# A change to a kernel

A Trainium2 kernel in raw Bass for eight cores. Each change is traced through the code before it is run; then its result is given, and at the end why.

## The inputs

From the reference program:

~~~python
D_MODEL = 1024
BATCH = 8
SEQ = 8192
DEPTH = 1
EPS = 1e-6
D_FF = 2816
A_WIDTH = 1024
A_GROUPS = 8
A_GROUP_DIM = A_WIDTH // A_GROUPS
A_CHUNK = 128
B_HEADS = 4
B_KEY_DIM = D_MODEL // 2
B_VAL_DIM = D_MODEL
B_HEAD_K = B_KEY_DIM // B_HEADS
B_HEAD_V = B_VAL_DIM // B_HEADS
B_GATE_RANK = 16
B_GATE_TAU = 16.0
B_CHUNK = 64
IN_SIZES = (A_WIDTH, A_WIDTH,
            B_KEY_DIM, B_KEY_DIM,
            B_VAL_DIM, B_VAL_DIM,
            B_GATE_RANK,
            2 * D_MODEL)
D_IN = sum(IN_SIZES)
kernel_name = "hybrid_gmlp_gla_macaron_block"
def setup_inputs(seed: int = 0) -> dict:
    key = jax.random.key(seed)
    ks = iter(jax.random.split(key, 32))
    L = DEPTH
    def w(shape, fan_in):
        return jax.random.normal(next(ks), shape, jnp.float32) * fan_in ** -0.5
    def gain(shape):
        return 1.0 + 0.1 * jax.random.normal(next(ks), shape, jnp.float32)
    def small(shape, scale):
        return scale * jax.random.normal(next(ks), shape, jnp.float32)
    return {
        "x": jax.random.normal(next(ks), (BATCH, SEQ, D_MODEL), jnp.float32),
        "ffn1_norm": gain((L, D_MODEL)),
        "ffn1_w_in": w((L, D_MODEL, 2 * D_FF), D_MODEL),
        "ffn1_w_out": w((L, D_FF, D_MODEL), D_FF),
        "mix_norm": gain((L, D_MODEL)),
        "w_in": w((L, D_MODEL, D_IN), D_MODEL),
        "b_gate": small((L, 2 * D_MODEL), 0.1),
        "a_ln_gain": gain((L, A_WIDTH)),
        "a_ln_bias": small((L, A_WIDTH), 0.02),
        "a_w_s": w((L, A_GROUPS, A_CHUNK, A_CHUNK), A_CHUNK),
        "a_b_s": gain((L, A_GROUPS, A_CHUNK)),
        "b_w_alpha": w((L, B_GATE_RANK, B_KEY_DIM), B_GATE_RANK),
        "b_b_alpha": small((L, B_KEY_DIM), 0.5),
        "b_head_norm": gain((L, B_HEADS, B_HEAD_V)),
        "w_proj_a": w((L, A_WIDTH, D_MODEL), A_WIDTH),
        "w_proj_b": w((L, B_VAL_DIM, D_MODEL), B_VAL_DIM),
        "w_o": w((L, D_MODEL, D_MODEL), D_MODEL),
        "ffn2_norm": gain((L, D_MODEL)),
        "ffn2_w_in": w((L, D_MODEL, 2 * D_FF), D_MODEL),
        "ffn2_w_out": w((L, D_FF, D_MODEL), D_FF),
        "final_norm": gain((D_MODEL,)),
    }
~~~

## The kernel

This version passes the check below. Parts that the changes do not touch are left out, as marked.

~~~python
import bisect
import numpy as np
from contextlib import ExitStack
import concourse.bass as bass
import concourse.mybir as mybir
from concourse.bass_utils import run_bass_kernel_spmd
F32 = mybir.dt.float32
BF16 = mybir.dt.bfloat16
AF = mybir.ActivationFunctionType
ALU = mybir.AluOpType
D = 1024
DFF = 2816
NF = DFF // 128
T = 512
# ... lines 15 to 19 left out
NRING = 5
NBANK = 8
C_U, C_VA, C_Q, C_K, C_VB, C_R, C_ALR, C_G = 0, 1024, 2048, 2560, 3072, 4096, 5120, 5136
MW_NAMES = ["u0", "u1", "va0", "va1", "q", "k", "vb0", "vb1", "r0", "r1",
            "g0", "g1", "g2", "g3", "p0", "p1", "p2", "p3", "wo0", "wo1"]
MW = {n: i for i, n in enumerate(MW_NAMES)}
class PT:
    __slots__ = ("bank", "ops", "left")
    def __init__(self):
        self.bank = None
        self.ops = []
        self.left = 0
class Op:
    __slots__ = ("eng", "fn", "deps", "idx", "signal", "sigidx", "dma", "sem", "semval",
                 "cost", "lat", "tab", "dcost", "order", "start", "end", "alloc", "pts", "prio")
class Prog:
# ... lines 36 to 41 stand in the diff
        self.rd = {}
        self.dma_cnt = {}
    def add(self, eng, fn, reads=(), writes=(), dma_sem=None, cost=100, lat=0, tab=None, dcost=0,
            alloc=(), after=(), prio=None):
        i = len(self.ops)
        deps = set(after)
        for k in reads:
# ... lines 49 to 68 left out
        op.eng, op.fn, op.deps, op.idx = eng, fn, deps, i
        op.signal, op.sigidx = False, -1
        op.dma = dma_sem is not None
        op.sem, op.semval = dma_sem, 0
        op.cost, op.lat, op.tab, op.dcost = cost, lat, tab, dcost
        op.order = -1
        op.start = op.end = 0
        op.alloc = list(alloc)
# ... lines 77 to 83 left out
    def schedule(self):
        ops = self.ops
# ... lines 86 to 94 left out
        order = {e: [] for e in self.ENGS}
# ... lines 96 to 113 left out
        head = ahead = 0
# ... lines 115 to 117 left out
        while done < n:
# ... lines 119 to 124 left out
            edge = heads[head][0] if head < len(heads) else n
            best = None
            for e in self.ENGS:
                if e in cache:
                    pick = cache[e]
                else:
                    pick = None
                    t = free[e]
                    if e == "pe":
# ... lines 134 to 141 stand in the diff
                            spare = k > 0 and j != allocs[ahead][1]
                            if k + spare > len(fb):
                                continue
                            if k:
                                s, banks = max(s, fb[k + spare - 1][0]), [b for _, b in fb[:k]]
                        if pick is None or s < pick[0]:
# ... lines 148 to 190 left out
        self.order = order
        self.seq = sorted(ops, key=lambda o: o.order)
    def finalize(self):
        ops = self.ops
# ... lines 195 to 213 left out
        seen = {e: {x: 0 for x in self.ENGS} for e in self.ENGS}
# ... lines 215 to 251 left out
    def emit(self, nc, es):
        self.finalize()
        ops = self.ops
        eng_sems = {}
        for e in self.ENGS:
            n = self.sig_cnt[e] // EPOCH + 1
            eng_sems[e] = [es.enter_context(nc.semaphore(f"e_{e}_{k}")) for k in range(n)]
        dma_sems = {name: es.enter_context(nc.semaphore(f"d_{name}")) for name in self.dma_cnt}
        block = es.enter_context(nc.Block())
        def run(engname, e):
            waited = {}
            table = None
            for op in self.order[engname]:
                need = {}
                for d in op.deps:
# ... lines 267 to 271 left out
                    else:
# ... lines 273 to 275 left out
                        sem = eng_sems[o.eng][ep]
# ... lines 277 to 287 left out
                if op.dma:
                    ins.then_inc(dma_sems[op.sem], 16)
                elif op.signal:
                    ins.then_inc(eng_sems[engname][op.sigidx // EPOCH], 1)
# ... lines 292 to 310 left out
TAB_EXP = ("exp",)
TAB_SILU = ("silu",)
# ... lines 313 to 315 left out
def build_nc(n_tok=SEQ):
    assert n_tok % T == 0
    n_pass = n_tok // T
    nc = bass.Bass("TRN2", target_bir_lowering=False, dynamic_dma_scratch_size=8192)
    P = Prog()
    es = ExitStack()
    def dram_in(name, shape):
        return nc.dram_tensor(name, list(shape), F32, kind="ExternalInput").ap()
    x_d = dram_in("x", (n_pass, 128, 8, T))
    w_src = {
# ... lines 326 to 329 left out
        "f2o": dram_in("w_f2o", (8, 128, NF * 128)),
    }
    walr_d = dram_in("walr", (128, 256))
    cols_d = dram_in("cols", (128, 96))
    wst_d = dram_in("wst", (128, 1024))
    bs_d = dram_in("bs_bc", (128, 1024))
# ... lines 336 to 347 stand in the diff
        total += g
    arena = sb("arena", (128, total * 256), F32)
    arena_b = arena[:].bitcast(BF16)
    class Buf:
        def __init__(self, start, dt, chunk, shift=0):
            self.g, self.dt, self.n = at_g[start] + shift if isinstance(start, str) else start, dt, chunk
            self.size = chunk * (4 if dt is F32 else 2) // 1024
        def ap(self, c=0, k=1):
            if self.dt is F32:
                o = self.g * 256 + c * self.n
                return arena[:, o:o + k * self.n]
            o = self.g * 512 + c * self.n
            return arena_b[:, o:o + k * self.n]
# ... lines 361 to 370 stand in the diff
    MT = Buf("mt", BF16, T)
    V = Buf("vb", BF16, 512)
    OGT = Buf("og", BF16, T)
    EE = Buf("EE", F32, T)
    OG = Buf("EE", BF16, 1024)
    AT = Buf("at", F32, T)
    SQ = Buf("sq", F32, T)
# ... lines 378 to 384 stand in the diff
    R = Buf("R", F32, 512)
    SBF = Buf("Sbf", BF16, 1024)
    RING = [Buf(at_g["ring"] + 8 * i, BF16, 4096) for i in range(NRING)]
    mask4 = sb("mask4", (128, 4, 128), BF16)
    WsTm = sb("WsTm", (128, 8, 128), BF16)
    wal4 = sb("wal4", (128, 512), BF16)
    walr = sb("walr", (128, 8, 32), BF16)
    ones_b = sb("ones_b", (128, 128), BF16)
    smask = sb("smask", (128, T), F32)
    cols = sb("cols", (128, 96), F32)
    small = sb("small", (128, 192), F32)
    ps = [es.enter_context(nc.psum_tensor(f"ps{b}", [128, 512], F32)) for b in range(NBANK)]
    CN_F1, CN_MX, CN_F2, CN_FIN, CN_BG, CN_HG = 0, 8, 16, 24, 32, 48
    CN_LG, CN_LB, CN_BA = 64, 72, 80
    eps_c = cols[:, 60:61]
# ... lines 400 to 402 left out
    negh = small[:, 20:24]
# ... lines 404 to 407 left out
    def pa(p, a=0, z=512):
        return ps[p.bank][:, a:z]
    PE_LAT = 200
    def c_act(n, k=1):
        return k * (95 + 0.833 * n)
# ... lines 413 to 417 left out
    def next_at():
        state["at"] += 1
        return state["at"] % 4
    def pe(items, reads, writes, n=512, start=True, stop=True, alloc=(), after=()):
        items = [(o, list(pp)) for o, pp in items]
        k = sum(len(pp) for _, pp in items)
        def fn(e):
            ins = None
            for o, pp in items:
                m = len(pp)
                oa = o()
                for i, (l, r) in enumerate(pp):
# ... lines 430 to 437 stand in the diff
        return P.add("pool", fn, reads, writes, cost=cost, lat=60)
    DMA_PLAIN, DMA_CAST = 1 / 330.0, 1 / 250.0
    def dma(eng, out, in_, reads, writes, sem, nbytes, cast=False, after=()):
        return P.add(eng, lambda e: e.dma_start(out=out, in_=in_), reads, writes, dma_sem=sem,
                     cost=550 if eng == "pool" else 60, dcost=nbytes * (DMA_CAST if cast else DMA_PLAIN),
                     after=after)
    bg = []
    def step(n=1):
        for _ in range(min(n, len(bg))):
            bg.pop(0)()
# ... lines 448 to 468 stand in the diff
        return RING[slot].ap()[:, 0:k * n].rearrange("p (k n) -> p k n", k=k)
    def v(fn, r, w, n=512):
        return dve(fn, r, w, n=n)
# ... lines 472 to 477 stand in the diff
        wal_st = EE.ap(3)
        wst_st = EE.ap(4, 2)
        bs_st = EE.ap(6, 2)
        k_u, k_w, k_wal, k_ws, k_bs = EE.key(1), EE.key(2), EE.key(3), EE.key(4, 2), EE.key(6, 2)
        dma("sp", u_st, umask_d, [], k_u, "c2", 65536)
        dma("sp", walr_st, walr_d, [], k_w, "c3", 131072)
# ... lines 484 to 495 stand in the diff
        def m4(e):
            ins = None
            for h in range(4):
                ins = e.tensor_copy(out=mask4[:, h, :], in_=u_st)
            return ins
        v(m4, k_u, [("mask4",)])
        def wsm(e):
            ins = None
            for g in range(8):
                ins = e.tensor_tensor(out=WsTm[:, g, :], in0=wst_st[:, g * 128:(g + 1) * 128], in1=u_st,
# ... lines 506 to 523 left out
        for part in range(3):
# ... lines 525 to 527 left out
            for half in range(2):
                pe([(lambda p=pp[half]: pa(p), [(ones_b[:], hi[:, half * 512:(half + 1) * 512])])],
                   [("ones",)] + k_hi, [pp[half]], start=part == 0, stop=part == 2,
                   alloc=[pp[half]] if part == 0 else ())
        def tabf(e):
            ins = None
            for g in range(8):
                ins = e.scalar_tensor_tensor(
                    out=TABA.ap()[:, g * 128:(g + 1) * 128], in0=pa(pp[g // 4], (g % 4) * 128, (g % 4 + 1) * 128),
                    scalar=cols[:, CN_LB + g:CN_LB + g + 1], in1=bs_st[:, g * 128:(g + 1) * 128],
# ... lines 538 to 588 stand in the diff
    def dense(p, pairs, wkeys, keys, cuts=None):
# ... lines 590 to 636 stand in the diff
            ins = None
            for kc in range(8):
                j = kc % 4
                ins = e.matmul(ps[p.bank][32 * j:32 * j + 32, :], walr[:, kc, :], H[hb].ap(kc),
                               start=kc < 4, stop=kc >= 4, tile_position=(0, 32 * j))
            return ins
        P.add("pe", fn, [("walr",)] + [k for x in HK(hb) for k in x], [p], cost=640, lat=PE_LAT, alloc=[p])
        dve(lambda e: e.tensor_copy(out=ALR.ap(), in_=pa(p)), [p], ALR.key())
    def decay_head(h, par):
        p = PT()
        pe([(lambda: pa(p), [(wal4[:, h * 128:(h + 1) * 128], ALR.ap())])], ALR.key() + [("wal4",)], [p], alloc=[p])
        i = next_at()
        act(lambda e: e.activation(out=AT.ap(i), in_=pa(p), func=AF.Exp, scale=-1.0, bias=nba[:, h:h + 1]),
            [p, ("nba",)], AT.key(i), n=620, tab=TAB_EXP)
        act(lambda e: e.activation(out=AT.ap(i), in_=AT.ap(i), func=AF.Ln, bias=one_c),
            AT.key(i) + [("cols",)], AT.key(i), n=620, tab=TAB_EXP)
        E1, E2 = EE.ap(2 * h), EE.ap(2 * h + 1)
        dve(lambda e: e.tensor_tensor_scan(out=E2, data0=smask[:], data1=AT.ap(i), initial=0.0,
                                           op0=ALU.mult, op1=ALU.add),
            [("smask",)] + AT.key(i), EE.key(2 * h + 1), n=1080)
        act(lambda e: e.activation(out=E1, in_=E2, func=AF.Exp, scale=-1.0 / 16.0),
            EE.key(2 * h + 1), EE.key(2 * h), tab=TAB_EXP)
        act(lambda e: e.activation(out=E2, in_=E2, func=AF.Exp, scale=1.0 / 16.0),
            EE.key(2 * h + 1), EE.key(2 * h + 1), tab=TAB_EXP)
        dve(lambda e: e.tensor_copy(out=dcols[par][:, 4 * h:4 * h + 4],
                                    in_=E1.rearrange("p (s n) -> p s n", s=4)[:, :, 127]),
            EE.key(2 * h), [("dcol", par, h)], n=64)
# ... lines 664 to 678 left out
    def mix_k(hb):
        slot, W = mws("k")
        for h in range(4):
# ... lines 682 to 684 left out
            if h % 2 == 1:
                P.add("sp", lambda e, h=h: e.dma_start_transpose(
                    out=KTv[:, h - 1:h + 1, :, :].rearrange("p h s n -> p (h s) n"), in_=MT.ap(3 + h, 2)),
                    MT.key(3 + h, 2), KT.key(h // 2), dma_sem=f"tk{h // 2}", cost=100, dcost=2000)
            step(1)
    def mix_q(hb):
        slot, W = mws("q")
# ... lines 692 to 741 left out
    def mix_vb(hb, par):
        sl = [mws("vb0"), mws("vb1")]
        for s in range(NSUB):
            for half in range(2):
                p = tok(*sl[half], s, hb)
                act(lambda e, s=s, half=half, p=p: e.copy(out=V.ap(2 * s + half), in_=pa(p)),
                    [p], V.key(2 * s + half))
                if half == 0:
                    scores(s)
                step(1)
            if s > 0:
                state_step(s - 1, par)
# ... lines 754 to 756 left out
        pool(lambda e: e.tensor_tensor(out=ap, in0=ap, in1=negh[:, 0:n], op=ALU.pow), keys + [("negh",)], keys,
             600 if n == 1 else 1050)
    def layer_norm(s):
        bn, mvv, _ = st(s)
        for half in range(2):
# ... lines 762 to 771 left out
        sl = [mws("va0"), mws("va1")]
# ... lines 773 to 780 left out
        sl = [mws("r0"), mws("r1")]
# ... lines 782 to 790 left out
    def out_chunk(s):
        tk = slice(s * 128, (s + 1) * 128)
        _, _, ss = st(s)
# ... lines 794 to 820 left out
        P.add("sp", lambda e: e.dma_start_transpose(out=OGTv[:, :, tk], in_=OG.ap(s)), OG.key(s), OGT.key(0, 8),
              dma_sem=f"to{s % 2}", cost=100, dcost=2000)
# ... lines 823 to 832 left out
    def mix_u(hb):
        for g in range(2):
            slot, W = mws(f"u{g}")
            for mi in range(4):
                m = 4 * g + mi
                p = feat(slot, W, mi * 128, hb)
                i = next_at()
                act(lambda e, i=i, p=p: e.activation(out=AT.ap(i), in_=pa(p), func=AF.Gelu),
                    [p], AT.key(i), tab=TAB_GELU)
                spatial(m)
                dve(lambda e, i=i, m=m: e.tensor_tensor(
# ... lines 844 to 851 stand in the diff
                m = 2 * j + jj
                tb = m % 2
                i1, i2 = next_at(), next_at()
                b1 = feat(sg, Wg, jj * 128, hb)
                act(lambda e, i1=i1, b1=b1, m=m: e.activation(
                    out=AT.ap(i1), in_=pa(b1), func=AF.Tanh, bias=bgh[:, m:m + 1], scale=0.5),
                    [b1, ("bgh",)], AT.key(i1), n=620, tab=TAB_TANH)
                b2 = feat(sg, Wg, (2 + jj) * 128, hb)
                act(lambda e, i2=i2, b2=b2, m=m: e.activation(
# ... lines 861 to 881 stand in the diff
                m = 4 * g + mi
                p = PT()
                dense(p, [(W[:, kc, mi * 128:(mi + 1) * 128], MT.ap(kc)) for kc in range(8)],
                      RING[slot].key(), [MT.key(c) for c in range(8)], (6, 7) if m < 2 else None)
                dve(lambda e, m=m, p=p: e.scalar_tensor_tensor(
# ... lines 887 to 956 stand in the diff
def _colmat(v):
    v = np.asarray(v, np.float32).reshape(-1, 128)
    return v.T
def _tiles(w, cols):
    w = w[:, cols]
    k = w.shape[0] // 128
    return w.reshape(k, 128, -1).transpose(1, 0, 2).reshape(128, -1)
def make_in_maps(inputs, n_tok=SEQ, n_cores=8):
    f = lambda k: np.ascontiguousarray(np.asarray(inputs[k], np.float32))
    n_pass = n_tok // T
    ar = np.arange
    cols = np.zeros((128, 96), np.float32)
# ... lines 969 to 975 left out
    cols[:, 61] = 1.0
    cols[:, 64:72] = _colmat(f("a_ln_gain")[0])
    cols[:, 72:80] = _colmat(f("a_ln_bias")[0])
    cols[:, 80:84] = _colmat(f("b_b_alpha")[0])
    wst = np.ascontiguousarray(f("a_w_s")[0].transpose(2, 0, 1)).reshape(128, 1024)
    bs = np.ascontiguousarray(np.broadcast_to(f("a_b_s")[0].reshape(1, 1024), (128, 1024)))
# ... lines 982 to 989 stand in the diff
    wpa, wpb, wo = f("w_proj_a")[0], f("w_proj_b")[0], f("w_o")[0]
    starts = {"u0": C_U, "u1": C_U + 512, "va0": C_VA, "va1": C_VA + 512, "q": C_Q, "k": C_K,
              "vb0": C_VB, "vb1": C_VB + 512, "r0": C_R, "r1": C_R + 512}
    mix = []
    for name in MW_NAMES:
        if name in starts:
            mix.append(_tiles(win, starts[name] + ar(512)))
        elif name[0] == "g":
            j = int(name[1])
            mix.append(_tiles(win, np.r_[C_G + 256 * j:C_G + 256 * j + 256,
                                         C_G + 1024 + 256 * j:C_G + 1024 + 256 * j + 256]))
# ... lines 1001 to 1008 stand in the diff
        "w_f1i": ffn_in(f("ffn1_w_in")[0]), "w_f1o": ffn_out(f("ffn1_w_out")[0]),
        "w_mix": np.stack(mix),
        "w_f2i": ffn_in(f("ffn2_w_in")[0]), "w_f2o": ffn_out(f("ffn2_w_out")[0]),
        "walr": np.ascontiguousarray(np.concatenate(
            [_tiles(win, C_ALR + ar(16)).reshape(128, 8, 16), np.zeros((128, 8, 16), np.float32)],
            axis=2).reshape(128, 256)),
# ... lines 1015 to 1026 left out
    return np.stack([np.asarray(y, np.float32).transpose(0, 3, 2, 1).reshape(n_tok, D) for y in ys], axis=0)
# ... lines 1028 to 1036 left out
~~~

## The check

Each version is built for the chip and then run in the instruction-level simulator with its race detector on. The run must end, and the outputs must be finite and agree with the reference within bounds. A version can fail by a data race, a semaphore race, a deadlock, NaN or inf, wrong values, a read of memory that it has not written, or a refusal by the build. The simulator fills memory that was never written with NaN and refuses most reads of bytes that still belong to an earlier tile. The race detector takes semaphore waits and drains, with what follows from them, as order. Queue order serves between TensorE's matmuls and transposes, except in the row-tile case below; on another engine it does not order a compute instruction's write after an earlier compute instruction's read, whatever the distance. It also counts as data races, when nothing orders them, two engines on one PSUM bank and 32-partition quadrant, reads included; two matmuls from different row tiles of one tiling mode into one bank and quadrant; and two Pool instructions in which different Q7 cores both read or both write the same 16 partitions, the cores being counted from each operand's start partition. A wait on an engine's compute instruction covers its earlier compute instructions. Most reads of SBUF or PSUM bytes last written under another tensor's name are refused, padding included.

## Change 1, to the kernel above

~~~diff
--- before.py
+++ after.py
@@ -36,6 +36,7 @@
     ENGS = ("pe", "act", "dve", "pool", "sp")
     SEM_NS = 90
     AHEAD = {"pe": 200, "act": 30, "dve": 30, "pool": 30, "sp": 400}
+    DMA_AHEAD = 400
     def __init__(self):
         self.ops = []
         self.lw = {}
@@ -134,8 +135,8 @@
                         fb = sorted((x, b) for b in range(NBANK) if (x := bank_time(b)) is not None)
                     cap = edge + self.AHEAD[e]
                     for pr, j in ready[e]:
-                        if pr > cap:
-                            break
+                        if pr > cap and (e != "pool" or not ops[j].dma or pr > edge + self.DMA_AHEAD):
+                            continue
                         s, banks = max(t, rt[j]), None
                         if e == "pe":
                             k = len(ops[j].alloc)
@@ -336,12 +337,13 @@
     wal_d = dram_in("wal4", (128, 512))
     umask_d = dram_in("umask", (128, 128))
     y_d = nc.dram_tensor("y", [n_pass, 128, 8, T], F32, kind="ExternalOutput").ap()
+    x2_d = nc.dram_tensor("s_x2", [128, 8, T], F32, kind="Internal").ap()
     w_scr = {k: nc.dram_tensor("s_" + k, list(v.shape), BF16, kind="Internal").ap() for k, v in w_src.items()}
     def sb(name, shape, dt):
         return es.enter_context(nc.sbuf_tensor("sb_" + name, list(shape), dt))
     layout = [("x0", 16), ("x1", 16), ("h0", 8), ("h1", 8), ("B", 22), ("u", 8), ("mt", 8), ("vb", 8),
-              ("og", 8), ("EE", 16), ("at", 8), ("sq", 8), ("acc", 2), ("sqb", 1), ("alr", 1), ("rstd", 2),
-              ("tabA", 4), ("kt", 4), ("sc", 4), ("R", 4), ("Sbf", 8), ("ring", 8 * NRING)]
+              ("og", 8), ("kt", 4), ("sc", 4), ("R", 4), ("Sbf", 8), ("tabA", 4), ("EE", 16), ("at", 8),
+              ("sq", 8), ("acc", 2), ("sqb", 1), ("alr", 1), ("rstd", 2), ("ring", 8 * NRING)]
     at_g, total = {}, 0
     for nm, g in layout:
         at_g[nm] = total
@@ -361,10 +363,13 @@
         def key(self, c=0, k=1):
             a = self.g + c * self.size
             return [("A", i) for i in range(a, a + k * self.size)]
-    X = [Buf("x0", F32, T), Buf("x1", F32, T)]
-    H = [Buf("h0", BF16, T), Buf("h1", BF16, T)]
-    Bt = Buf("B", BF16, T)
-    B2 = Buf("u", BF16, T)
+    X = [Buf("x0", F32, T), Buf("x1", F32, T), Buf("EE", F32, T)]
+    H = [Buf("h0", BF16, T), Buf("h1", BF16, T), Buf("u", BF16, T, 44)]
+    BB = [Buf("B", BF16, T), Buf("u", BF16, T), Buf("u", BF16, T, 22)]
+    XR = Buf("u", F32, T, 44)
+    WST = Buf("u", F32, 1024, 22)
+    PST = Buf("B", F32, 2048)
+    TMP = Buf("B", F32, T, 16)
     G = Buf("B", F32, 1024)
     Gh = Buf("B", F32, 512)
     U = Buf("u", BF16, T)
@@ -378,7 +383,7 @@
     ACC = Buf("acc", F32, T)
     SQB = Buf("sqb", BF16, T)
     ALR = Buf("alr", BF16, T)
-    RSTD = Buf("rstd", F32, T)
+    RS = [Buf("rstd", F32, T), Buf("tabA", F32, T), Buf("tabA", F32, T, 2)]
     TABA = Buf("tabA", F32, 1024)
     KT = Buf("kt", BF16, 1024)
     SC = Buf("sc", BF16, 512)
@@ -430,8 +435,8 @@
                     ins = e.matmul(oa, l, r, start=start and i == 0, stop=stop and i == m - 1)
             return ins
         return P.add("pe", fn, reads, writes, cost=c_mm(n, k), lat=PE_LAT, alloc=alloc, after=after)
-    def act(fn, reads, writes, n=512, k=1, tab=None, cost=None):
-        return P.add("act", fn, reads, writes, cost=cost or c_act(n, k), lat=75, tab=tab)
+    def act(fn, reads, writes, n=512, k=1, tab=None, cost=None, after=()):
+        return P.add("act", fn, reads, writes, cost=cost or c_act(n, k), lat=75, tab=tab, after=after)
     def dve(fn, reads, writes, n=512, k=1, fast=1):
         return P.add("dve", fn, reads, writes, cost=c_dve(n, k, fast), lat=90)
     def pool(fn, reads, writes, cost):
@@ -448,21 +453,63 @@
     def flush():
         step(len(bg))
     seen = set()
-    def stream(kind, j):
-        src = w_src[kind][j]
-        scr = w_scr[kind][j]
-        n = src.shape[-1]
+    def next_slot():
         slot = state["wcnt"] % NRING
         state["wcnt"] += 1
-        dst = RING[slot].ap()[:, 0:n]
+        return slot
+    def stream(kind, j, after=(), dst=None):
+        src, scr = w_src[kind][j], w_scr[kind][j]
+        n = src.shape[-1]
+        slot = next_slot() if dst is None else None
+        buf, q = (RING[slot], f"{slot}") if dst is None else (dst, f"e{dst.g}")
+        d = buf.ap()[:, 0:n]
         if (kind, j) not in seen:
             seen.add((kind, j))
-            dma("pool", dst, src, [], RING[slot].key(), f"wc{slot}", 128 * n * 4, cast=True)
-            dma("sp", scr, dst, RING[slot].key(), [("scr", kind, j)], f"ws{slot}", 128 * n * 2)
+            dma("pool", d, src, [], buf.key(), f"wc{q}", 128 * n * 4, cast=True, after=after)
+            dma("sp", scr, d, buf.key(), [("scr", kind, j)], f"ws{q}", 128 * n * 2)
         else:
-            dma("sp", dst, scr, [("scr", kind, j)], RING[slot].key(), f"w{slot}", 128 * n * 2)
+            dma("sp", d, scr, [("scr", kind, j)], buf.key(), f"w{q}", 128 * n * 2, after=after)
+        return slot if dst is None else dst
+    def stream_staged(kind, j):
+        slot = next_slot()
+        seen.add((kind, j))
+        for g in range(4):
+            dma("sp", WST.ap(g), w_src[kind][j][:, g * 1024:(g + 1) * 1024], [], WST.key(g), f"wst{g}", 524288)
+            kk = Buf(RING[slot].g, BF16, 1024).key(g)
+            act(lambda e, g=g: e.copy(out=RING[slot].ap()[:, g * 1024:(g + 1) * 1024], in_=WST.ap(g)),
+                WST.key(g), kk, n=1024)
         return slot
+    def store_w(slot, kind, j, after=()):
+        dma("sp", w_scr[kind][j], RING[slot].ap(), RING[slot].key(), [("scr", kind, j)], f"ws{slot}", 1048576,
+            after=after)
+    def convert(name, after):
+        i = MW[name]
+        seen.add(("mw", i))
+        dma("pool", w_scr["mw"][i], w_src["mw"][i], [], [("scr", "mw", i)], "cv", 2097152, cast=True, after=after)
+    def stream_p(j):
+        i = MW[f"p{j}"]
+        slot = next_slot()
+        seen.add(("mw", i))
+        src = w_src["mw"][i]
+        half = Buf(RING[slot].g, BF16, 2048)
+        dma("pool", half.ap(0), src[:, 0:2048], [], half.key(0), f"pc{slot}", 1048576, cast=True)
+        pst = PST.ap(j % 2)
+        dma("sp", pst, src[:, 2048:4096], [], PST.key(j % 2), f"ps{j % 2}", 1048576)
+        def scale(e):
+            ins = None
+            for kc in range(8):
+                ins = e.activation(out=half.ap(1)[:, kc * 256:(kc + 1) * 256], in_=pst[:, kc * 256:(kc + 1) * 256],
+                                   func=AF.Copy, scale=cols[:, CN_HG + kc:CN_HG + kc + 1])
+            return ins
+        act(scale, PST.key(j % 2) + [("cols",)], half.key(1), n=256, k=8)
+        store_w(slot, "mw", i)
+        return slot, RING[slot].ap().rearrange("p (g k n) -> p g k n", g=2, k=8)
     def mws(name):
+        if name[0] == "p":
+            if ("mw", MW[name]) not in seen:
+                return stream_p(int(name[1]))
+            slot = stream("mw", MW[name])
+            return slot, RING[slot].ap().rearrange("p (g k n) -> p g k n", g=2, k=8)
         slot = stream("mw", MW[name])
         return slot, wview(slot, 8, 512)
     def wview(slot, k, n):
@@ -472,6 +519,7 @@
     def setup0():
         dma("sp", cols[:], cols_d, [], [("cols",)], "c0", 50000)
         v(lambda e: e.memset(ones_b[:], 1.0), [], [("ones",)])
+        v(lambda e: e.memset(negh, -0.5), [], [("negh",)], n=8)
     def setup():
         u_st = EE.ap(1)[:, 0:128]
         walr_st = EE.ap(2)[:, 0:256]
@@ -484,12 +532,9 @@
         dma("sp", wal_st, wal_d, [], k_wal, "c4", 262144)
         dma("sp", wst_st, wst_d, [], k_ws, "c5", 524288)
         dma("sp", bs_st, bs_d, [], k_bs, "c6", 524288)
-        v(lambda e: e.memset(negh, -0.5), [], [("negh",)], n=8)
         v(lambda e: e.memset(smask[:], 1.0), [], [("smask",)])
         v(lambda e: e.memset(smask[:].rearrange("p (s n) -> p s n", s=4)[:, :, 0:1], 0.0),
           [("smask",)], [("smask",)], n=8)
-        v(lambda e: e.memset(R.ap(0, 2), 0.0), [], R.key(0, 2), n=1024)
-        v(lambda e: e.memset(SBF.ap(0), 0.0), [], SBF.key(0), n=1024)
         v(lambda e: e.memset(dcols[1], 1.0), [], [("dcol", 1, h) for h in range(4)], n=16)
         v(lambda e: e.tensor_copy(out=walr[:].rearrange("p k n -> p (k n)"), in_=walr_st), k_w, [("walr",)])
         v(lambda e: e.tensor_copy(out=wal4[:], in_=wal_st), k_wal, [("wal4",)])
@@ -538,51 +583,52 @@
                     op0=ALU.mult, op1=ALU.add)
             return ins
         v(tabf, pp + [("cols",)] + k_bs, TABA.key(), n=2000)
-    def scale_p(j):
-        st_f = EE.ap(0, 4).rearrange("p (k n) -> p k n", k=8)
-        dst = Buf("og", BF16, 4096)
-        dv = dst.ap().rearrange("p (k n) -> p k n", k=8)
-        src = w_src["mw"][MW[f"p{j}"]].rearrange("p (k n) -> p k n", k=8)
-        dma("sp", st_f, src[:, :, 256:512], [], EE.key(0, 4), "ps", 128 * 2048 * 4)
-        dma("pool", dv[:, :, 0:256], src[:, :, 0:256], [], dst.key(), "pc", 128 * 2048 * 4, cast=True)
-        for kc in range(8):
-            act(lambda e, kc=kc: e.activation(out=dv[:, kc, 256:512], in_=st_f[:, kc, :], func=AF.Copy,
-                                              scale=cols[:, CN_HG + kc:CN_HG + kc + 1]),
-                EE.key(0, 4) + [("cols",)], dst.key(), n=256)
-        dma("sp", w_scr["mw"][MW[f"p{j}"]], dst.ap(), dst.key(), [("scr", "mw", MW[f"p{j}"])], "pw",
-            128 * 4096 * 2)
-        seen.add(("mw", MW[f"p{j}"]))
-    def norm_sq(b, c):
-        i = c % 4
-        act(lambda e: e.activation(out=SQ.ap(i), in_=X[b].ap(c), func=AF.Square), X[b].key(c), SQ.key(i))
-        if c % 2 == 1:
-            dst = ACC if c == 1 else SQ
-            o = ACC.ap() if c == 1 else SQ.ap(i - 1)
-            dve(lambda e: e.tensor_tensor(out=o, in0=SQ.ap(i - 1), in1=SQ.ap(i), op=ALU.add),
-                SQ.key(i - 1, 2), ACC.key() if c == 1 else SQ.key(i - 1))
-            if c > 1:
-                o2, k2 = (SQB.ap(), SQB.key()) if c == 7 else (ACC.ap(), ACC.key())
-                dve(lambda e: e.tensor_tensor(out=o2, in0=ACC.ap(), in1=SQ.ap(i - 1), op=ALU.add),
-                    ACC.key() + SQ.key(i - 1), k2)
-    def norm_finish(b, cn, hb=None):
-        def head():
-            p = PT()
-            pe([(lambda: pa(p), [(ones_b[:], SQB.ap())])], [("ones",)] + SQB.key(), [p], alloc=[p])
-            act(lambda e: e.activation(out=RSTD.ap(), in_=pa(p), func=AF.Ln, bias=eps_c, scale=1.0 / D),
-                [p, ("cols",)], RSTD.key(), tab=TAB_EXP)
-            act(lambda e: e.activation(out=RSTD.ap(), in_=RSTD.ap(), func=AF.Exp, scale=-0.5),
-                RSTD.key(), RSTD.key(), tab=TAB_EXP)
+    def setup_state():
+        v(lambda e: e.memset(R.ap(0, 2), 0.0), [], R.key(0, 2), n=1024)
+        v(lambda e: e.memset(SBF.ap(0), 0.0), [], SBF.key(0), n=1024)
+    NSETS = [([0, 1, 2, 3], ACC), ([0, 1], ACC), ([2], Buf("sq", F32, T, 6))]
+    def norm_sq(b, c, ns=0):
+        tiles, acc = NSETS[ns]
+        i = tiles[c % len(tiles)]
+        sq, ksq = (acc.ap(), acc.key()) if c == 0 else (SQ.ap(i), SQ.key(i))
+        act(lambda e: e.activation(out=sq, in_=X[b].ap(c), func=AF.Square), X[b].key(c), ksq)
+        if c > 0:
+            o, ko = (SQB.ap(), SQB.key()) if c == 7 else (acc.ap(), acc.key())
+            dve(lambda e: e.tensor_tensor(out=o, in0=acc.ap(), in1=sq, op=ALU.add), acc.key() + ksq, ko)
+    def rstd_of(p, r):
+        act(lambda e: e.activation(out=RS[r].ap(), in_=pa(p), func=AF.Ln, bias=eps_c, scale=1.0 / D),
+            [p, ("cols",)], RS[r].key(), tab=TAB_EXP)
+        act(lambda e: e.activation(out=RS[r].ap(), in_=RS[r].ap(), func=AF.Exp, scale=-0.5),
+            RS[r].key(), RS[r].key(), tab=TAB_EXP)
+    def norm_head(r=0):
+        p = PT()
+        pe([(lambda: pa(p), [(ones_b[:], SQB.ap())])], [("ones",)] + SQB.key(), [p], alloc=[p])
+        rstd_of(p, r)
+    def norm_finish(b, cn, hb=None, r=0):
         def one(c):
             src = X[b].ap(c)
             dst, key = (src, X[b].key(c)) if hb is None else (H[hb].ap(c), H[hb].key(c))
             dve(lambda e: e.scalar_tensor_tensor(
-                out=dst, in0=src, scalar=cols[:, cn + c:cn + c + 1], in1=RSTD.ap(), op0=ALU.mult, op1=ALU.mult),
-                X[b].key(c) + RSTD.key() + [("cols",)], key, n=560)
-        return [head] + [lambda c=c: one(c) for c in range(8)]
-    def load_x(p):
-        b = p % 2
+                out=dst, in0=src, scalar=cols[:, cn + c:cn + c + 1], in1=RS[r].ap(), op0=ALU.mult, op1=ALU.mult),
+                X[b].key(c) + RS[r].key() + [("cols",)], key, n=560)
+        return [lambda: norm_head(r)] + [lambda c=c: one(c) for c in range(8)]
+    def raw_in(b, cn, hb, c, eng):
+        g = cols[:, cn + c:cn + c + 1]
+        if eng == "act":
+            act(lambda e: e.activation(out=H[hb].ap(c), in_=X[b].ap(c), func=AF.Copy, scale=g),
+                X[b].key(c) + [("cols",)], H[hb].key(c), n=560)
+        else:
+            dve(lambda e: e.tensor_scalar(out=H[hb].ap(c), in0=X[b].ap(c), scalar1=g, scalar2=1.0,
+                                          op0=ALU.mult, op1=ALU.mult),
+                X[b].key(c) + [("cols",)], H[hb].key(c))
+    def load_x(p, b=None, src=None, after=()):
+        b = p % 2 if b is None else b
+        last = None
         for c in range(8):
-            dma("sp", X[b].ap(c), x_d[p, :, c, :], [], X[b].key(c), f"x{b}{c}", 128 * T * 4)
+            s_ = x_d[p, :, c, :] if src is None else src[:, c, :]
+            last = dma("sp", X[b].ap(c), s_, [] if src is None else [("x2s", c)], X[b].key(c), f"x{b}{c}",
+                       128 * T * 4, after=after)
+        return last
     def store_y(p, c):
         b = p % 2
         dma("sp", y_d[p, :, c, :], X[b].ap(c), X[b].key(c), [("y", b, c)], f"y{b}{c}", 128 * T * 4)
@@ -590,47 +636,124 @@
         cuts = [0] + list(cuts or []) + [len(pairs)]
         for a, z in zip(cuts[:-1], cuts[1:]):
             kk = [k for x in keys[a:z] for k in x]
-            pe([(lambda: pa(p), pairs[a:z])], wkeys + kk, [p], start=a == 0, stop=z == len(pairs),
-               alloc=[p] if a == 0 else ())
+            last = pe([(lambda a=a, z=z: pa(p), pairs[a:z])], wkeys + kk, [p], start=a == 0, stop=z == len(pairs),
+                      alloc=[p] if a == 0 else ())
+        return last
     def HK(hb):
         return [H[hb].key(c) for c in range(8)]
-    def ffn_in(hb, kin, j, B):
-        slot = stream(kin, j)
-        W = wview(slot, 8, 512)
+    def ffn_evict(ba, bb, B, c, r):
+        i = next_at()
+        if r is None:
+            act(lambda e: e.activation(out=AT.ap(i), in_=pa(ba), func=AF.Silu), [ba], AT.key(i), tab=TAB_SILU)
+            dve(lambda e: e.tensor_tensor(out=B.ap(c), in0=pa(bb), in1=AT.ap(i), op=ALU.mult),
+                [bb] + AT.key(i), B.key(c))
+            return
+        i2 = next_at()
+        dve(lambda e: e.tensor_tensor(out=AT.ap(i), in0=pa(ba), in1=RS[r].ap(), op=ALU.mult),
+            [ba] + RS[r].key(), AT.key(i))
+        act(lambda e: e.activation(out=AT.ap(i), in_=AT.ap(i), func=AF.Silu), AT.key(i), AT.key(i), tab=TAB_SILU)
+        dve(lambda e: e.tensor_tensor(out=AT.ap(i2), in0=pa(bb), in1=RS[r].ap(), op=ALU.mult),
+            [bb] + RS[r].key(), AT.key(i2))
+        dve(lambda e: e.tensor_tensor(out=B.ap(c), in0=AT.ap(i), in1=AT.ap(i2), op=ALU.mult),
+            AT.key(i) + AT.key(i2), B.key(c))
+    def ffn_in(hb, slot, j, B, r=None):
+        W = RING[slot].ap().rearrange("p (g k n) -> p g k n", g=4, k=8)
+        wk = Buf(RING[slot].g, BF16, 1024)
+        last = None
         for jj in range(2):
-            c = 2 * j + jj
-            i = next_at()
-            ba, bb = PT(), PT()
-            dense(ba, [(W[:, kc, jj * 128:(jj + 1) * 128], H[hb].ap(kc)) for kc in range(8)],
-                  RING[slot].key(), HK(hb))
-            act(lambda e, i=i, ba=ba: e.activation(out=AT.ap(i), in_=pa(ba), func=AF.Silu),
-                [ba], AT.key(i), tab=TAB_SILU)
-            dense(bb, [(W[:, kc, (2 + jj) * 128:(3 + jj) * 128], H[hb].ap(kc)) for kc in range(8)],
-                  RING[slot].key(), HK(hb))
-            dve(lambda e, i=i, bb=bb, c=c: e.tensor_tensor(
-                out=B.ap(c), in0=pa(bb), in1=AT.ap(i), op=ALU.mult), [bb] + AT.key(i), B.key(c))
+            tiles = []
+            for g in (2 * jj, 2 * jj + 1):
+                p = PT()
+                last = dense(p, [(W[:, g, kc, :], H[hb].ap(kc)) for kc in range(8)], wk.key(g), HK(hb))
+                tiles.append(p)
+            ffn_evict(tiles[0], tiles[1], B, 2 * j + jj, r)
             step(1)
-    def ffn_out(b, kout, m, B):
-        slot = stream(kout, m)
-        Wo = wview(slot, NF, 128)
+        return last
+    def ffn_in_wide(hb, slot, j, B, r=None):
+        W = RING[slot].ap().rearrange("p (g k n) -> p g k n", g=4, k=8)
+        tiles = [PT() for _ in range(4)]
+        last = None
+        for kc in range(8):
+            for g in range(4):
+                last = pe([(lambda g=g: pa(tiles[g]), [(W[:, g, kc, :], H[hb].ap(kc))])],
+                          Buf(RING[slot].g, BF16, 1024).key(g) + H[hb].key(kc), [tiles[g]],
+                          start=kc == 0, stop=kc == 7, alloc=[tiles[g]] if kc == 0 else ())
+        for jj in range(2):
+            ffn_evict(tiles[2 * jj], tiles[2 * jj + 1], B, 2 * j + jj, r)
+            step(1)
+        return last
+    def ffn_row(slot, m, B):
+        W = slot.ap()[:, 0:NF * 128].rearrange("p (k n) -> p k n", k=NF)
         p = PT()
-        dense(p, [(Wo[:, kc, :], B.ap(kc)) for kc in range(NF)], RING[slot].key(),
-              [B.key(c) for c in range(NF)], (14, 18, 20, 21) if m == 0 else (18,) if m == 1 else None)
+        last = dense(p, [(W[:, kc, :], B.ap(kc)) for kc in range(NF)], slot.key(), [B.key(c) for c in range(NF)],
+                     (14, 18, 20, 21) if m == 0 else (18,) if m == 1 else None)
+        return p, last
+    def ffn_out(b, slot, m, B, ns=0):
+        p, last = ffn_row(RING[slot], m, B)
         dve(lambda e: e.scalar_tensor_tensor(
             out=X[b].ap(m), in0=pa(p), scalar=0.5, in1=X[b].ap(m), op0=ALU.mult, op1=ALU.add),
             [p] + X[b].key(m), X[b].key(m))
-        norm_sq(b, m)
+        norm_sq(b, m, ns)
+        return last
+    def ffn_out2(slot, m, B):
+        i = m % 4
+        dma("sp", XR.ap(i), x_d[2, :, m, :], [], XR.key(i), f"xr{i}", 262144)
+        p, last = ffn_row(RING[slot], m, B)
+        dve(lambda e: e.scalar_tensor_tensor(
+            out=XR.ap(i), in0=pa(p), scalar=0.5, in1=XR.ap(i), op0=ALU.mult, op1=ALU.add),
+            [p] + XR.key(i), XR.key(i))
+        dma("sp", x2_d[:, m, :], XR.ap(i), XR.key(i), [("x2s", m)], f"xs{i}", 262144)
+        return last
     def ffn(b, hb, kin, kout, hooks=None):
         hooks = hooks or {}
         for j in range(11):
-            ffn_in(hb, kin, j, Bt)
-            if ("i", j) in hooks:
-                hooks[("i", j)]()
+            ffn_in(hb, stream(kin, j), j, BB[0])
         flush()
         for m in range(8):
-            ffn_out(b, kout, m, Bt)
+            ffn_out(b, stream(kout, m), m, BB[0])
             if m in hooks:
                 hooks[m]()
+    def ffn_last(b, hb):
+        for j in range(11):
+            (ffn_in_wide if j == 0 else ffn_in)(hb, stream("f2i", j), j, BB[0], 0)
+        sl = [RING[stream("f2o", m)] if m < 5 else stream("f2o", m, dst=Buf("u", BF16, 4096, 8 * (m - 5)))
+              for m in range(8)]
+        def piece(a, z):
+            n = z - a
+            for m in range(8):
+                W = sl[m].ap()[:, 0:NF * 128].rearrange("p (k n) -> p k n", k=NF)
+                p = PT()
+                pe([(lambda p=p: pa(p, 0, n), [(W[:, kc, :], BB[0].ap(kc)[:, a:z]) for kc in range(NF)])],
+                   sl[m].key() + [k for c in range(NF) for k in BB[0].key(c)], [p], n=n, alloc=[p])
+                xs = X[b].ap(m)[:, a:z]
+                kx = [("xp", m, a)]
+                dve(lambda e, p=p, xs=xs: e.scalar_tensor_tensor(
+                    out=xs, in0=pa(p, 0, n), scalar=0.5, in1=xs, op0=ALU.mult, op1=ALU.add),
+                    [p] + X[b].key(m), kx, n=n)
+                o = ACC if m == 0 else SQ
+                oi = o.ap(0 if m == 0 else m % 4)[:, 0:n]
+                ko = o.key(0 if m == 0 else m % 4)
+                act(lambda e, xs=xs, oi=oi: e.activation(out=oi, in_=xs, func=AF.Square), kx, ko, n=n)
+                if m > 0:
+                    t, kt_ = (SQB.ap()[:, 0:n], SQB.key()) if m == 7 else (ACC.ap()[:, 0:n], ACC.key())
+                    dve(lambda e, t=t, oi=oi: e.tensor_tensor(out=t, in0=ACC.ap()[:, 0:n], in1=oi, op=ALU.add),
+                        ACC.key() + ko, kt_, n=n)
+            ph = PT()
+            pe([(lambda: pa(ph, 0, n), [(ones_b[:], SQB.ap()[:, 0:n])])], [("ones",)] + SQB.key(), [ph], n=n,
+               alloc=[ph])
+            rs = RS[0].ap()[:, 0:n]
+            act(lambda e: e.activation(out=rs, in_=pa(ph, 0, n), func=AF.Ln, bias=eps_c, scale=1.0 / D),
+                [ph, ("cols",)], RS[0].key(), tab=TAB_EXP, n=n)
+            act(lambda e: e.activation(out=rs, in_=rs, func=AF.Exp, scale=-0.5), RS[0].key(), RS[0].key(),
+                tab=TAB_EXP, n=n)
+            for m in range(8):
+                xs = X[b].ap(m)[:, a:z]
+                dve(lambda e, m=m, xs=xs: e.scalar_tensor_tensor(
+                    out=xs, in0=xs, scalar=cols[:, CN_FIN + m:CN_FIN + m + 1], in1=rs, op0=ALU.mult, op1=ALU.mult),
+                    RS[0].key() + [("cols",), ("xp", m, a)], [("xp", m, a)], n=n)
+                dma("sp", y_d[n_pass - 1, :, m, a:z], xs, [("xp", m, a)], [("yp", m, a)], f"yl{m}", 128 * n * 4)
+        for a, z in ((0, 256), (256, 384), (384, 512)):
+            piece(a, z)
     def decay_alr(hb):
         p = PT()
         def fn(e):
@@ -844,8 +967,10 @@
                     out=U.ap(m), in0=AT.ap(i), in1=EE.ap(4 + m % 2), op=ALU.mult),
                     AT.key(i) + EE.key(4 + m % 2), U.key(m))
                 step(1)
-    def mix_gate(hb):
+    def mix_gate(hb, hooks=()):
         for j in range(4):
+            if j in hooks:
+                hooks[j]()
             sg, Wg = mws(f"g{j}")
             sp_, Wp = mws(f"p{j}")
             for jj in range(2):
@@ -861,21 +986,21 @@
                     out=AT.ap(i2), in_=pa(b2), func=AF.Tanh, bias=bgh[:, 8 + m:9 + m], scale=0.5),
                     [b2, ("bgh",)], AT.key(i2), n=620, tab=TAB_TANH)
                 b4, b3 = PT(), PT()
-                dense(b4, [(Wp[:, kc, jj * 128:(jj + 1) * 128], U.ap(kc)) for kc in range(8)],
+                dense(b4, [(Wp[:, 0, kc, jj * 128:(jj + 1) * 128], U.ap(kc)) for kc in range(8)],
                       RING[sp_].key(), [U.key(c) for c in range(8)], (4, 6, 7) if m == 0 else None)
                 dve(lambda e, i1=i1, b4=b4, tb=tb: e.scalar_tensor_tensor(
-                    out=EE.ap(6 + tb), in0=AT.ap(i1), scalar=1.0, in1=pa(b4), op0=ALU.add, op1=ALU.mult),
-                    AT.key(i1) + [b4], EE.key(6 + tb))
-                dense(b3, [(Wp[:, kc, (2 + jj) * 128:(3 + jj) * 128], OGT.ap(kc)) for kc in range(8)],
+                    out=TMP.ap(tb), in0=AT.ap(i1), scalar=1.0, in1=pa(b4), op0=ALU.add, op1=ALU.mult),
+                    AT.key(i1) + [b4], TMP.key(tb))
+                dense(b3, [(Wp[:, 1, kc, jj * 128:(jj + 1) * 128], OGT.ap(kc)) for kc in range(8)],
                       RING[sp_].key(), [OGT.key(c) for c in range(8)])
                 dve(lambda e, i2=i2, b3=b3: e.scalar_tensor_tensor(
                     out=AT.ap(i2), in0=AT.ap(i2), scalar=1.0, in1=pa(b3), op0=ALU.add, op1=ALU.mult),
                     AT.key(i2) + [b3], AT.key(i2))
                 dve(lambda e, i2=i2, tb=tb, m=m: e.tensor_tensor(
-                    out=MT.ap(m), in0=EE.ap(6 + tb), in1=AT.ap(i2), op=ALU.add),
-                    AT.key(i2) + EE.key(6 + tb), MT.key(m))
+                    out=MT.ap(m), in0=TMP.ap(tb), in1=AT.ap(i2), op=ALU.add),
+                    AT.key(i2) + TMP.key(tb), MT.key(m))
                 step(1)
-    def mix_out(b):
+    def mix_out(b, hooks=(), raw=None):
         for g in range(2):
             slot, W = mws(f"wo{g}")
             for mi in range(4):
@@ -887,70 +1012,159 @@
                     out=X[b].ap(m), in0=pa(p), scalar=0.5, in1=X[b].ap(m), op0=ALU.mult, op1=ALU.add),
                     [p] + X[b].key(m), X[b].key(m))
                 norm_sq(b, m)
+                if raw is not None:
+                    raw_in(b, CN_F2, raw, m, "act")
                 step(1)
+                if m in hooks:
+                    hooks[m]()
     def decay_hooks(hb, par):
         return {1: lambda: decay_alr(hb), 2: lambda: decay_head(0, par), 3: lambda: decay_head(1, par),
                 4: lambda: decay_head(2, par), 5: lambda: decay_head(3, par)}
-    hcnt = [0]
-    def next_h():
-        hcnt[0] += 1
-        return hcnt[0] % 2
-    setup0()
-    load_x(0)
-    h1 = next_h()
-    for c in range(8):
-        norm_sq(0, c)
-    bg.extend(norm_finish(0, CN_F1, h1))
-    flush()
-    def late():
+    def shared_f1():
+        setup0()
+        slot = {0: stream_staged("f1i", 0)}
+        lx = [0, 0, 0]
+        lx[0] = load_x(0)
+        def first(b, s):
+            p = PT()
+            for c in range(8):
+                raw_in(b, CN_F1, b, c, "dve")
+                sqc = Buf("sq", BF16, T).ap(c % 4)
+                kq = Buf("sq", BF16, T).key(c % 4)
+                act(lambda e, c=c, sqc=sqc: e.activation(out=sqc, in_=X[b].ap(c), func=AF.Square), X[b].key(c), kq)
+                pe([(lambda p=p: pa(p), [(ones_b[:], sqc)])], [("ones",)] + kq, [p], start=c == 0, stop=c == 7,
+                   alloc=[p] if c == 0 else ())
+            rstd_of(p, b)
+        first(0, 0)
+        e0 = ffn_in_wide(0, slot[0], 0, BB[0], 0)
+        lx[1] = load_x(1)
+        first(1, 0)
+        slot[1] = stream_staged("f1i", 1)
+        e1 = ffn_in_wide(1, slot[0], 0, BB[1], 1)
+        store_w(slot[0], "f1i", 0, after=[e1])
+        slot[2] = stream("f1i", 2, after=[lx[1]])
+        lx[2] = load_x(2, 2, after=[lx[1]])
+        ffn_in(0, slot[1], 1, BB[0], 0)
+        e1 = ffn_in(1, slot[1], 1, BB[1], 1)
+        store_w(slot[1], "f1i", 1, after=[e1])
+        for c in range(8):
+            norm_sq(2, c)
+        bg.extend(norm_finish(2, CN_F1, 2, 2))
+        order = [(0, 2), (1, 2), (2, 0), (2, 1), (2, 2)] + [(b, j) for j in range(3, 11) for b in range(3)]
+        names = ["k", "q", "vb0", "vb1", "va0", "va1", "r0", "r1", "u0", "u1", "g0", "g1"]
+        for b, j in order:
+            if (b, j) == (2, 0):
+                flush()
+            if j not in slot:
+                slot[j] = stream("f1i", j, after=[lx[2]])
+            e = ffn_in(b, slot[j], j, BB[b], b if b < 2 else None)
+            if b == 0 and j >= 3:
+                convert(names.pop(0), [e])
         setup()
-        for j in range(4):
-            scale_p(j)
-        if n_pass > 1:
-            load_x(1)
-    hm = next_h()
-    ffn(0, h1, "f1i", "f1o", {("i", 1): late})
-    bg.extend(norm_finish(0, CN_MX, hm))
-    flush()
-    decay_alr(hm)
-    for h in range(4):
-        decay_head(h, 0)
+        slot = {}
+        for t in range(11):
+            for b, m in ((0, t), (1, t - 1), (2, t - 3)):
+                if not 0 <= m < 8:
+                    continue
+                if m not in slot:
+                    slot[m] = stream("f1o", m)
+                if b < 2:
+                    e = ffn_out(b, slot[m], m, BB[b], 1 + b)
+                else:
+                    e = ffn_out2(slot[m], m, BB[b])
+                if b == 0 and m % 2 == 1:
+                    convert(names.pop(0), [e])
+                if (b, m) == (0, 7):
+                    for f in norm_finish(0, CN_MX, 0):
+                        f()
+                    decay_alr(0)
+                    for h in range(4):
+                        decay_head(h, 0)
+                if (b, m) == (1, 7):
+                    bg.extend(norm_finish(1, CN_MX, 1))
+        setup_state()
+    def shared_f2(fin):
+        load_x(2, 2, x2_d)
+        slot = {}
+        for b, j in [(0, 0), (0, 1), (1, 0), (1, 1)] + [(b, j) for j in range(2, 11) for b in range(2)]:
+            if j not in slot:
+                slot[j] = stream("f2i", j)
+            if (b, j) == (1, 0):
+                flush()
+            if (b, j) == (0, 4):
+                bg.extend([(lambda c=c: norm_sq(2, c)) for c in range(8)])
+            if (b, j) == (1, 10):
+                bg.extend(norm_finish(2, CN_MX, 0))
+            ffn_in(b, slot[j], j, BB[b])
+        slot = {}
+        hooks = decay_hooks(0, 0)
+        for t in range(9):
+            for b, m in ((0, t), (1, t - 1)):
+                if not 0 <= m < 8:
+                    continue
+                if m not in slot:
+                    slot[m] = stream("f2o", m)
+                ffn_out(b, slot[m], m, BB[b], 1 + b)
+                step(4)
+                if (b, m) == (0, 7):
+                    fin.extend(final(0))
+            if t in hooks:
+                flush()
+                hooks[t]()
+        fin.extend(final(1))
+    def final(p):
+        f = norm_finish(p % 2, CN_FIN)
+        return [f[0]] + [(lambda c=c: (f[1 + c](), store_y(p, c))) for c in range(8)]
+    assert n_pass >= 3
+    shared_f1()
     fin = []
     for p in range(n_pass):
         b = p % 2
         last = p + 1 == n_pass
+        h1 = (p + 1) % 2 if p > 1 else None
+        hm = p % 2
+        h2 = hm
         bg.extend(fin)
         mix_k(hm)
         mix_q(hm)
+        if p != 2:
+            flush()
+        mix_vb(hm, b)
         flush()
-        if not last:
-            if p > 0:
-                load_x(p + 1)
-            h1 = next_h()
-        mix_vb(hm, b)
+        if p == 2:
+            load_x(2, 0, x2_d)
+        if p > 1 and not last:
+            load_x(p + 1)
         mix_va(hm)
         mix_r(hm, b)
         mix_u(hm)
-        if not last:
+        if p > 1 and not last:
             bg.extend([(lambda c=c, b=b: (norm_sq(1 - b, c), norm_sq(1 - b, c + 1))) for c in range(0, 8, 2)])
             bg.extend([lambda: None] + norm_finish(1 - b, CN_F1, h1))
-        mix_gate(hm)
-        mix_out(b)
+        if p == 0:
+            mix_gate(hm, {3: lambda: (decay_alr(1), decay_head(0, 1))})
+            mix_out(b, {0: lambda: decay_head(1, 1), 1: lambda: decay_head(2, 1), 2: lambda: decay_head(3, 1)})
+        else:
+            mix_gate(hm)
+            mix_out(b, raw=h2 if last else None)
         flush()
-        h2 = next_h()
+        fin = []
+        if p == 0:
+            fin = norm_finish(0, CN_F2, 0)
+            continue
+        if last:
+            norm_head()
+            ffn_last(b, h2)
+            break
         bg.extend(norm_finish(b, CN_F2, h2))
-        if not last:
-            ffn(1 - b, h1, "f1i", "f1o")
-            hm = next_h()
-            bg.extend(norm_finish(1 - b, CN_MX, hm))
-            ffn(b, h2, "f2i", "f2o", decay_hooks(hm, 1 - b))
-        else:
-            flush()
-            ffn(b, h2, "f2i", "f2o")
-        fin_ = norm_finish(b, CN_FIN)
-        fin = [fin_[0]] + [(lambda c=c, p=p, f=fin_: (f[1 + c](), store_y(p, c))) for c in range(8)]
-    bg.extend(fin)
-    flush()
+        if p == 1:
+            shared_f2(fin)
+            continue
+        ffn(1 - b, h1, "f1i", "f1o")
+        hm = h1
+        bg.extend(norm_finish(1 - b, CN_MX, hm))
+        ffn(b, h2, "f2i", "f2o", decay_hooks(hm, 1 - b))
+        fin = final(p)
     P.emit(nc, es)
     es.close()
     return nc
@@ -982,8 +1196,8 @@
     wal = np.zeros((4, 32, 512), np.float32)
     wal[:, 0:16] = f("b_w_alpha")[0]
     def ffn_in(w):
-        return np.stack([_tiles(w, np.r_[256 * j:256 * j + 256, DFF + 256 * j:DFF + 256 * j + 256])
-                         for j in range(11)])
+        return np.stack([np.concatenate([_tiles(w, o + 128 * (2 * j + jj) + ar(128)) for jj in range(2)
+                                         for o in (0, DFF)], axis=1) for j in range(11)])
     def ffn_out(w):
         return np.stack([_tiles(w, np.r_[128 * m:128 * m + 128]) for m in range(8)])
     win = f("w_in")[0]
@@ -1001,8 +1215,7 @@
         elif name[0] == "p":
             j = int(name[1])
             c = 256 * j + ar(256)
-            mix.append(np.concatenate([wpa[:, c].reshape(8, 128, 256), wpb[:, c].reshape(8, 128, 256)],
-                                      axis=2).transpose(1, 0, 2).reshape(128, -1))
+            mix.append(np.concatenate([_tiles(wpa, c), _tiles(wpb, c)], axis=1))
         else:
             mix.append(_tiles(wo, 512 * int(name[2]) + ar(512)))
     shared = {
~~~

### Trace

1. The diff in order.
- Scheduler: `DMA_AHEAD = 400`. A Pool DMA may be picked beyond the cap, and `break` becomes `continue`.
- DRAM: new `s_x2`. The arena layout is reordered.
- Bufs: `X[2]` on EE, `H[2]`, `BB`, `XR`, `WST`, `PST`, `TMP`, `RS[0..2]`.
- `act` gains `after`. `next_slot`, `stream_staged`, `store_w`, `convert` (sem `cv`) and `stream_p` are new.
- Setup: `negh` moves to `setup0`, and the R/SBF memsets move to `setup_state`.
- Norm: `norm_sq` takes a set, `norm_head`/`norm_finish` take an `r`, and `raw_in` is new.
- FFN: grouped weights, `ffn_in_wide`, `ffn_out2`, `ffn_last`.
- Mixing: TMP replaces EE 6/7, plus hooks.
- Driver: `shared_f1`, `shared_f2`, `final`. The host tiling changes for ffn_in and p.

2. Layout in KiB units: x0 0-15, x1 16-31, h0 32-39, h1 40-47, B 48-69, u 70-77, mt 78-85, vb 86-93, og 94-101, kt 102-105, sc 106-109, R 110-113, Sbf 114-121, tabA 122-125, EE 126-141, at 142-149, sq 150-157, acc 158-159, sqb 160, alr 161, rstd 162-163, ring 164-203. The total is 204 both before and after, so space does not grow. BB[1] = 70-91, BB[2] = 92-113, H[2] and XR = 114-121, WST = 92-107, PST = 48-63, TMP = 64-67, RS[1] = 122-123, RS[2] = 124-125. Keys are numbered by these units, so aliases are tracked.

3. Scheduler. Could skipping over the cap create a cycle? Candidates still come from `ready`, so dependencies are met in the schedule and queue order follows it. A PSUM allocation applies only to `pe`, which keeps its cap. No cycle follows from the printed lines.

4. Weight tiling. The host order is (jj0 gate, jj0 up, jj1 gate, jj1 up), each 8*128 = 1024 columns. The view `g=4,k=8` with g = 2jj, 2jj+1 matches, and tiles[0] goes to Silu. The p weights are two blocks of 8*256 = 2048, matching `g=2,k=8`, and `scale` covers the second block with CN_HG+kc. Both agree.

5. First passes. `stream_staged` fills WST 92-107 and ACT casts it into the ring. The second staging waits for the reads of the first by key. BB[2] is first written at (2,0), after both. RS[1] and RS[2] lie on tabA and are last used in the f1i loop, while `setup()` writes TABA after it. X[2] lies on EE, is consumed by the flush at (2,0), and `ffn_out2` reloads x from `x_d`. Lines 506 to 523 hold the setup's split operand `hi`. Their buffer is not printed, so its overlap with live BB[1]/BB[2] cannot be judged.

6. SBF and R: `setup_state()` runs after the last `ffn_out2`, so XR and BB[2] are dead by then and the state starts at zero. Closed by program order plus keys.

7. `convert`: all twelve DMAs use `"cv"`, with distinct keys ("scr","mw",i) and only a PE dependency. Is DMA i+1 ordered after completion of DMA i? The printed lines give no such edge. The Trainium skill, on DMA bandwidth and descriptors, says that two in-flight DMAs sharing a semaphore can satisfy a lower wait with the later one's increments. The read of `k` would wait for an intermediate value. `add` lines 49 to 68 could chain DMAs of one semaphore and are left out. `dma_cnt` is made in `__init__`, so something there may use it. Possible semaphore race, undecided.

8. `norm_sq` sets. Set 0 uses tiles 0-3 with ACC, set 1 tiles 0,1 with ACC, set 2 tile 2 with SQ chunk 3 (`sq`+6). Batches 0 and 1 interleave as (0,t),(1,t-1), and their accumulators differ. At c == 7, however, both write the single `SQB`. Does each head read SQB before the other batch's c == 7?

9. In `shared_f1`: at t=7, (0,7) writes SQB and `for f in norm_finish(0, CN_MX, 0): f()` records the head at once. Then (1,7) at t=8 writes SQB with the WAR edge, and its head comes from `bg` in mix_k of p=0. Correct there.

10. In `shared_f2`: at t=7, `ffn_out(0, ..., 7, ..., 1)` writes SQB with pass 0's sum of squares. Next comes `fin.extend(final(0))`. `final` only returns closures, the first being `f[0]`, which is `norm_head(r)`. `fin` is the list passed from the main loop, not `bg`, so `step(4)` and `flush()` do not run it. (1,6) follows. At t=8, `ffn_out(1, ..., 7, ..., 2)` has c == 7 and `o, ko = (SQB.ap(), SQB.key())`, so SQB now holds pass 1's sum.

11. Does anything run final(0)'s head between? After t=8 the function adds `final(1)` and returns, and the loop does `continue`. At p=2, `bg.extend(fin)` queues final(0)'s head first, and the first `step(1)` of mix_k records its matmul. It depends on the last recorded writer of SQB, which is (1,7). RS[0] therefore becomes pass 1's rstd. X[0] chunks, holding pass 0, are multiplied by it and stored by `store_y(0, c)`. The second head reads the same SQB for pass 1, which is right. All edges exist, so this is no race: y[0] gets another 512 tokens' normalisation.

12. Size. Mean squares over 1024 features of unrelated tokens differ by some per cent, so rstd is off by a few per cent, more for the extreme tokens. The values stay finite. Whether the bounds catch this depends on the tolerance, which is not printed.

13. Other reuse in `shared_f2`. X[2] is loaded from x2_d, squares are taken after (0,4), and `norm_finish(2, CN_MX, 0)` starts in (1,10), after H[0]'s last read at (0,10). It has ended by the flush at t=1, before the decay hooks overwrite EE. At p=2 the residual reloads into X[0] after the steps that stored y0. These hold.

14. `ffn_last`. f2o 5-7 go to 70-93, and MT/U/V are dead by then. The DVE update writes key "xp" and only reads the X key. Is the earlier ACT read of X in `raw_in` ordered? The update needs PSUM from BB[0], which needs H from that ACT op, and BB[0] also needs RS[0], hence the squares. Ordered transitively. The three stores on `yl{m}` have no later reader of an intermediate count.

15. Weighing. The SQB overwrite in `shared_f2` is certain on every schedule and yields finite, wrong output for the first 512 tokens. The `cv` semaphore would be reported earlier if no hidden chaining exists. A loose tolerance could let the rstd error through. The forecast is wrong values.

Verdict before the run: it gives wrong values (chance of passing: 20 in 100).

### Result

The version failed with a semaphore race.

~~~text
SemaphoreRace: SP (I-49601) waits for semaphore $110 d_cv >= 176, which can be met by Pool (I-48619) (incremented it to 176) and also by Pool (I-48621) (incremented it to 192): on hardware the wait may pass after either.
~~~

## Trying a fix

Step 7 found this fault. `g0` is the eleventh `convert`, so its SP wait on `d_cv` is 176. Pool I-48619 supplies that count; I-48621, for `g1`, reaches 192 on the same `"cv"`, unordered. Each conversion needs its own semaphore.

~~~diff
--- before.py
+++ after.py
@@ -486,5 +486,5 @@
         i = MW[name]
         seen.add(("mw", i))
-        dma("pool", w_scr["mw"][i], w_src["mw"][i], [], [("scr", "mw", i)], "cv", 2097152, cast=True, after=after)
+        dma("pool", w_scr["mw"][i], w_src["mw"][i], [], [("scr", "mw", i)], f"cv{i}", 2097152, cast=True, after=after)
     def stream_p(j):
         i = MW[f"p{j}"]
~~~

Twelve conversions now use twelve semaphores, each incremented once to 16, so no wait on them can be met by another conversion. The eleven extra semaphores likely fit. The larger risk is the second fault of steps 10 and 11: `SQB` is overwritten in `shared_f2` before the first final head reads it. That gives finite errors in `y[0]`, which the bounds may well refuse, so failure is the likelier outcome. Chance of passing: 27 in 100.

The patched version passed the check.

The run confirms that separate semaphores clear the race; the patched version was not run on a chip. The patch cures the fault and keeps the conversions' overlap, for eleven more semaphores. "Each conversion needs its own semaphore" is too strong: making each conversion wait for the previous one's completion would also do, at the cost of that overlap. The forecast's "failure is the likelier outcome" did not hold: the bounds admit what the `SQB` overwrite does to `y[0]`, which still needs mending.

## Why change 1 failed

The message says that the wait can pass after either of two increments. An increment that a wait does not count is safe when it is ordered after the wait, or after the increments that the wait counts; the one from I-48621 is ordered after neither. `convert` goes DRAM to DRAM, reads no key and writes its own `("scr", "mw", i)`, so keys never chain one conversion to the next. `after=[e]` gates each on a PE op, not on the previous DMA's completion. Why the checker named this total and no smaller one is not settled by the printed lines.

A chip could be harmed too. The Trainium skill's page on DMA bandwidth and descriptors says that the SDMA engines a DMA uses finish independently, and that a later DMA's early increments can fill an earlier one's count. SP could then load a partly written block. No chip run shows how often.

Before the change, `scale_p` also shared `"pc"` and `"pw"`, but all four rounds used the one `og` buffer, whose keys chained them. `convert` has no such buffer.

The trace in hindsight. Step 7 found the fault, then closed it as "undecided" on a possible hidden chain, and took `k` as the example. The printed code pointed the other way: it names semaphores per slot or chunk (`wc{q}`, `w{q}`, `x{b}{c}`, `xs{i}`), each tied to a reused buffer, while `"cv"` has twelve independent destinations.

Step 15 went wrong by ranking the `SQB` overwrite first, although step 12 had left the tolerance open. Rechecked, the overwrite stands: `final(0)`'s head is only stored in `fin`, `(1,7)` rewrites `SQB`, and both heads then read pass 1's sum. The patched version keeps those lines and passed, so the bounds admit the result. The size of the error was not measured, and the pass does not make the values right.

Step 14's comfort about `yl{m}` (no reader of an intermediate count) is the very test that `"cv"` fails: its loads do wait on intermediate totals.

To carry over. When a change issues several DMAs on one semaphore and a consumer waits for an intermediate total, check that every DMA whose increment the wait does not count is ordered after that wait, or after the completion of the DMAs that it counts. A shared buffer or an explicit wait can give that order. An `after` edge to an instruction on another engine gives it only if that instruction itself follows the wait or those completions; here nothing orders the increment for `g1` in that way.
